# A change to a kernel

A Trainium2 kernel in raw Bass. Each change is traced through the code before it is run; then its result is given, and at the end why.

## The inputs

From the reference program:

~~~python
D_MODEL = 1024
BATCH = 1
SEQ = 512
DEPTH = 1
GRID_W = 64
CTX_LEN = 256
CTX_CHUNK = 64
N_MOD = 6
EPS = 1e-6
HG_HEADS = 8
HG_HEAD_K = 128
HG_HEAD_V = D_MODEL // HG_HEADS
HG_KEY = HG_HEADS * HG_HEAD_K
HG_VAL = HG_HEADS * HG_HEAD_V
GLA_HEADS = 4
GLA_KEY = D_MODEL // 2
GLA_VAL = D_MODEL
GLA_HEAD_K = GLA_KEY // GLA_HEADS
GLA_HEAD_V = GLA_VAL // GLA_HEADS
GLA_GATE_RANK = 16
GLA_GATE_NORMALIZER = 16.0
IN_SIZES = (HG_KEY, HG_KEY, HG_KEY, HG_VAL, HG_VAL,
            GLA_KEY, GLA_KEY, GLA_VAL, GLA_VAL, GLA_GATE_RANK, GLA_GATE_RANK,
            D_MODEL, D_MODEL)
D_IN = 3 * HG_KEY + 2 * HG_VAL + 2 * GLA_KEY + 2 * GLA_VAL + 2 * GLA_GATE_RANK + 2 * D_MODEL
PEER_HEADS = 8
PEER_N_KEYS = 128
PEER_EXPERTS = PEER_N_KEYS * PEER_N_KEYS
PEER_QUERY_DIM = 256
PEER_SUB_DIM = PEER_QUERY_DIM // 2
PEER_TOPK = 16
PEER_BLOCK = 128
DEPTH_2 = 2
N_MIXERS = 2
N_MLA = (DEPTH_2 + 1) // 2
N_SSM = DEPTH_2 // 2
MLA_HEADS = 8
QK_NOPE = 128
QK_ROPE = 64
V_DIM = 128
def setup_inputs(seed=0):
    out = dict(first_inputs(seed))
    for name, value in second_inputs(seed + 1).items():
        if name != "x":
            out[name + "_2"] = value
    return out
def setup_inputs(seed=0):
    import zlib
    import numpy as np
    out = dict(_drawn_inputs(seed))
    spreads = {}
    factors = {'ctx': 3.577,
     'c_ctx': 5.181,
     'ada_b': 3.529,
     'hgrn_norm_g': 4.296,
     'gla_gk_w': 3.053,
     'gla_gk_b': 8.0,
     'gla_norm_g': 5.169,
     'norm_ffn_g': 8.0,
     'peer_wq': 3.45,
     'peer_k1': 3.535,
     'peer_k2': 3.52,
     'peer_u': 3.854,
     'peer_v': 3.451,
     'mla_q_norm_2': 8.0,
     'mla_kv_norm_2': 8.0,
     'ssm_log_dt_2': 61.936,
     'ssm_a_re_2': 64.0,
     'ssm_a_im_2': 56.2,
     'ssm_b_re_2': 64.0,
     'ssm_b_im_2': 64.0,
     'ssm_c_re_2': 64.0,
     'ssm_c_im_2': 64.0,
     'ssm_b_glu_2': 64.0,
     'mlp_b1_2': 8.0,
     'mlp_b2_2': 6.099,
     'mod_mix_b_2': 8.0,
     'mod_ffn_b_2': 5.087,
     'ln_mix_b_2': 3.738,
     'ln_ffn_b_2': 3.894}
    for name, (base, spread) in spreads.items():
        noise = np.random.default_rng([zlib.crc32(name.encode()), seed]).standard_normal(out[name].shape)
        drawn = base * np.exp(spread * noise) if base else spread * noise
        out[name] = jnp.asarray(drawn.astype(out[name].dtype))
    for name, factor in factors.items():
        out[name] = (out[name] * factor).astype(out[name].dtype)
    return out
~~~

## The kernel

This version passes the check below. Parts that the changes do not touch are left out, as marked.

~~~python
import concourse.bass as bass
from concourse import mybir
from contextlib import ExitStack
import math
import numpy as np
F32 = mybir.dt.float32
U32 = mybir.dt.uint32
I32 = mybir.dt.int32
F32R = mybir.dt.float32r
ALU = mybir.AluOpType
ACT = mybir.ActivationFunctionType
AXX = mybir.AxisListType.X
# ... lines 13 to 15 left out
D = 1024
# ... lines 17 to 41 left out
class Steps:
    def __init__(self, eng, sem):
        self.eng, self.sem, self.n, self.turn = eng, sem, 0, 0
# ... lines 45 to 47 left out
    def sync(self, passed=None):
        self.eng.wait_ge(self.sem, self.turn + self.n)
        if passed is not None:
            self.eng.sem_inc(passed, 1)
# ... lines 52 to 54 left out
    def loop(self, n, per, body):
        at = self.n
        with self.eng.Fori(0, n) as i:
            self.turn = i * per if per else 0
            body(i)
        assert self.n - at == per, (self.sem, self.n - at)
        self.n, self.turn = at + per * n, 0
# ... lines 62 to 67 left out
class Phase:
# ... lines 69 to 75 left out
    def sb(self, name, shape, dt=F32):
        return self.ctx.enter_context(self.nc.sbuf_tensor(f"{self.name}_{name}", shape, dt))
    def banks(self, name, n=1):
        return self.ctx.enter_context(self.nc.psum_tensor(f"{self.name}_{name}", [P, n * 512], F32))
    def sems(self, *names):
        out = [self.nc.alloc_semaphore(f"{self.name}_{n}") for n in names]
        SPENT.extend(out)
        return out if len(out) > 1 else out[0]
    def block(self):
        return self.ctx.enter_context(self.nc.Block())
def stream(sp, slots, tiles, n, ready, used):
    r = len(slots)
    for s in range(min(r, n)):
        sp.dma_start(slots[s], tiles(s)).then_inc(ready[s], 16)
    if n > r:
        assert n % r == 0
        with sp.Fori(0, n // r - 1) as i:
            for s in range(r):
                sp.wait_ge(used, i * r + (s + 1))
                sp.dma_start(slots[s], tiles(i * r + (r + s))).then_inc(ready[s], 16)
class Modulation:
    def __init__(self, nc, K, ph, d, first, tiles, R, vecs, ring=None, rows=None, prod=None):
        self.nc, self.K, self.d, self.first, self.tiles, self.vecs = nc, K, d, first, tiles, vecs
        V = len(vecs)
        self.ring = ph.sb("mod_ring", [P, R, D]) if ring is None else ring
        self.rows = ph.sb("c_rows", [P, V, D]) if rows is None else rows
        self.prod = ph.sb("mod_prod", [P, V, D]) if prod is None else prod
        self.ready = ph.sems(*[f"mod_in{i}" for i in range(R)])
        self.rows_in, self.sig, self.silu, self.multiplied, self.summed, self.v = ph.sems(
            "c_rows_in", "c_sigmoid", "c_silu", "mod_multiplied", "mod_summed", "mod_biased")
    def load(self, eng):
        for n, (row, _) in enumerate(self.vecs):
            eng.dma_start(self.rows[:, n, :], self.d["c_rows"][row].partition_broadcast(P)).then_inc(self.rows_in, 16)
        stream(eng, [self.ring[:, s, :] for s in range(self.ring.shape[1])], lambda t: self.d["w_mod"][t + self.first],
               self.tiles, self.ready, self.multiplied)
    def start_act(self, act):
        V = len(self.vecs)
        act.sem_inc(self.summed, V)
        act.wait_ge(self.rows_in, 16 * V)
        self.nc.scalar.activation(self.prod[:], self.rows[:], ACT.Sigmoid).then_inc(self.sig, 1)
    def start_mul(self, eng, V_):
        eng.wait_ge(self.sig, 1)
        V_.tensor_tensor(self.rows[:], self.rows[:], self.prod[:], ALU.mult).then_inc(self.silu, 1)
        eng.wait_ge(self.silu, 1)
    def multiply(self, eng, V_, n, slot, at):
        V = len(self.vecs)
        eng.wait_ge(self.ready[slot], at + 16)
        for u in range(V):
            eng.wait_ge(self.summed, n * V + (u + 1))
            ins = V_.tensor_tensor(self.prod[:, u, :], self.ring[:, slot, :], self.rows[:, u, :], ALU.mult)
            ins.then_inc(self.multiplied if u == V - 1 else self.silu, 1)
    def sum(self, act, n):
        for u, (_, at) in enumerate(self.vecs):
            V = len(self.vecs)
# ... lines 130 to 140 stand in the diff
        st.sync()
        return st
def front(nc, K, d):
    MT, BY_ROWS = 16, 6
    order = [n for pair in zip(range(BY_ROWS, 2 * BY_ROWS), range(BY_ROWS)) for n in pair] + list(range(2 * BY_ROWS, MT))
    with Phase(nc, "front") as ph:
        ring = ph.sb("ring", [P, MT, D])
        small = ph.sb("small", [P, 5, 16])
        cc = ph.sb("c", [P, 2, KT, 2])
        sq = ph.sb("sq", [P, KT, T])
        total = ph.sb("total", [P, T])
        total_c = ph.sb("total_c", [P, TC])
        rows = ph.sb("c_rows", [P, 2, D])
        prod = ph.sb("prod", [P, 2, 2, D])
        rstd = ph.sb("rstd", [P, T])
        rstd_c = ph.sb("rstd_c", [P, TC])
        mod_ps = ph.banks("mod_ps")
        sums = ph.banks("sums")
        sums_c = ph.banks("sums_c")
        ready = ph.sems(*[f"w_ready{n}" for n in range(MT)])
        c_in, vec_in, x_in0, x_in1, ctx_in, lb_in, lb_exp, sig, silu, sq_done, added, sum_done, ln_done, rstd_done, e_done, mod_done, v, g_step = ph.sems(
            "c_in", "vec_in", "x_in0", "x_in1", "ctx_in", "lb_max", "lb_exp", "c_sigmoid", "c_silu", "sq_done", "added", "sum_done", "ln_done",
            "rstd_done", "e_done", "mod_done", "v", "g_step")
        rows_in, rows_sig, rows_silu, multiplied, summed = ph.sems("rows_in", "rows_sigmoid", "rows_silu", "multiplied", "summed")
        block = ph.block()
        H = KT // 2
        @block.sync
        def _(sp):
            sp.dma_start(cc[:, 0], d["c_cols"]).then_inc(c_in, 16)
            for u in range(2):
                sp.dma_start(rows[:, u, :], d["c_rows"][u].partition_broadcast(P)).then_inc(rows_in, 16)
            for i, n in enumerate(order):
                sp.dma_start(ring[:, n, :], d["w_mod" if n < BY_ROWS else "w_mod_in"][n]).then_inc(ready[n], 16)
                if i == 5:
                    sp.dma_start(K.hc[:], d["ctxT"].rearrange("(k p) t -> p k t", p=P)).then_inc(ctx_in, 16)
            sp.wait_ge(e_done, KT)
            for m in range(len(K.hg_ready)):
                sp.dma_start(K.x[:].rearrange("p (r a) t -> p r (a t)", r=4)[:, m, :], d["w_hg"][m]).then_inc(K.hg_ready[m], 16)
        @block.gpsimd
        def _(g):
            st = Steps(g, g_step)
            st.do(nc.gpsimd.memset(K.ones[:], 1.0))
            st.do(nc.gpsimd.memset(K.ident[:], 0.0))
            st.do(nc.gpsimd.memset(K.segf[:], 1.0))
            st.do(nc.gpsimd.memset(K.tri[:], 1.0))
            st.sync()
            st.do(nc.gpsimd.affine_select(out=K.ident[:], in_=K.ident[:], compare_op=ALU.not_equal, fill=1.0,
                                          base=0, pattern=[[-1, P]], channel_multiplier=1))
            st.do(nc.gpsimd.memset(K.segf[:, 0:T + 1:PR], 0.0))
            st.do(nc.gpsimd.affine_select(out=K.tri[:, 0, :], in_=K.tri[:, 0, :], compare_op=ALU.is_ge, fill=0.0,
                                          base=0, pattern=[[1, PR]], channel_multiplier=-1))
# ... lines 192 to 196 left out
        def _(pe):
            M = nc.tensor.matmul
            pe.wait_ge(silu, 1)
            for n in range(BY_ROWS, MT):
# ... lines 201 to 207 left out
                pe.wait_ge(ready[n], 16)
                for k in range(KT):
                    last = M(mod_ps[:, 2 * n:2 * n + 2], ring[:, n, k * P:(k + 1) * P], cc[:, 0, k, :], start=k == 0, stop=k == KT - 1)
            last.then_inc(mod_done, 1)
        @block.scalar
        def _(act):
# ... lines 214 to 221 left out
            A(prod[:, 0], rows[:], ACT.Sigmoid).then_inc(rows_sig, 1)
# ... lines 223 to 230 left out
            def row_sums(n):
                for u, at in enumerate((0, MOD_TILES)):
                    act.wait_ge(multiplied, 2 * n + u + 1)
                    A(prod[:, n % 2, u, :], prod[:, n % 2, u, :], ACT.Copy, accum_out=K.mod[:, at + n:at + n + 1]).then_inc(summed, 1)
# ... lines 235 to 250 left out
        def _(dve):
# ... lines 252 to 260 left out
            V.tensor_tensor(cc[:, 0], cc[:, 0], cc[:, 1], ALU.mult).then_inc(silu, 1)
# ... lines 262 to 267 left out
            V.tensor_tensor(rows[:], rows[:], prod[:, 0], ALU.mult).then_inc(rows_silu, 1)
# ... lines 269 to 276 left out
            def multiply(n):
                dve.wait_ge(ready[n], 16)
                for u in range(2):
                    if n >= 2:
                        dve.wait_ge(summed, 2 * (n - 2) + u + 1)
                    V.tensor_tensor(prod[:, n % 2, u, :], ring[:, n, :], rows[:, u, :], ALU.mult).then_inc(multiplied, 1)
            multiply(0)
            add_squares(0)
            multiply(1)
            multiply(2)
# ... lines 287 to 290 left out
            multiply(3)
            multiply(4)
            multiply(5)
# ... lines 294 to 297 left out
            dve.wait_ge(summed, 2 * BY_ROWS)
            b, g0 = VEC["mod_b"][0], VEC["norm_mix_g"][0]
            ps = mod_ps[:, 0:2 * MT].rearrange("p (n u) -> p u n", u=2)
            for u, at in enumerate((0, MOD_TILES)):
                m, n = K.mod[:, at:at + BY_ROWS], K.mod[:, at + BY_ROWS:at + MT]
# ... lines 303 to 305 left out
            for dst, at in ((K.gs_mix, 8), (K.gs_ctx, MOD_TILES + 8)):
                st.then(V.tensor_scalar(dst[:], K.mod[:, at:at + 8], 1.0, None, ALU.add))
# ... lines 308 to 310 left out
def heads_phase(nc, K, d, name, w_dram, heads, vt, gate_norm, y, scan_scale, lora=False):
# ... lines 312 to 318 left out
    with Phase(nc, name) as ph:
        if hg:
            R = 4
            ring4 = K.x[:].rearrange("p (r a) t -> p r (a t)", r=R)
            ring = [ring4[:, s, :] for s in range(R)]
        else:
            R = 3
            ring_sb = ph.sb("ring", [P, R, KT * P])
            ring = [ring_sb[:, s, :] for s in range(R)]
# ... lines 328 to 365 left out
        ready = K.hg_ready if hg else ph.sems(*[f"w_ready{i}" for i in range(R)])
# ... lines 367 to 385 left out
        def _(sp):
# ... lines 387 to 391 left out
            for m in range(R if hg else 0, heads * NW):
                if m >= R:
                    sp.wait_ge(w_lo, m - R + 1)
                sp.dma_start(ring[m % R], w_dram[m]).then_inc(ready[m % R], 16)
        @block.gpsimd
        def _(g):
            if lora:
                nc.gpsimd.memset(gw[:], 0.0).then_inc(zeroed, 1)
            for m in range(2 if hg else 0, heads * NW):
                g.wait_ge(w_hi, m + 1)
                nc.gpsimd.tensor_tensor(wp[:, m % 2, 1, :], ring[m % R], wp[:, m % 2, 0, :].bitcast(F32),
                                        ALU.subtract).then_inc(w_lo, 1)
        @block.tensor
        def _(pe):
# ... lines 406 to 523 left out
            def product(H, r, pace):
# ... lines 525 to 538 left out
                while not end:
# ... lines 540 to 587 left out
        def _(act):
            A = nc.scalar.activation
            st = Steps(act, a)
            def high(m):
                if m < heads * NW:
                    act.wait_ge(ready[m % R], 16 * (m // R + 1))
                    A(wp[:, m % 2, 0, :], ring[m % R], ACT.Copy).then_inc(w_hi, 1)
            def store(H, r, dst, func=ACT.Copy, done=None, **kw):
                n = role(H, r)
                act.wait_ge(proj_done, n + 1)
                if r in WITH_CTX:
                    ins = A(dst[:, T:N], con(n), func, **kw)
                    if done is not None:
                        ins.then_inc(done, 1)
# ... lines 602 to 744 left out
        def _(dve):
# ... lines 746 to 828 left out
            def finish(h):
                dve.wait_ge(rstd_done, h + 1)
                for u in range(vt):
                    st.then(V.scalar_tensor_tensor(out=osq[:], in0=o_ps[u][:, 0:T], scalar=gate_norm[:, u:u + 1],
                                                   in1=rstd[:], op0=ALU.mult, op1=ALU.mult))
                    if u == 0:
                        dve.wait_ge(sg_ready, h + 1)
                    V.tensor_tensor(y[:, h * vt + u, :], osq[:], sgate[:, u, :], ALU.mult).then_inc(y_done, 1)
                    dve.wait_ge(y_done, h * vt + u + 1)
            if hg:
                def modulated(n):
                    src, gain, shift = ((K.h, K.gs_mix, 0), (K.hc, K.gs_ctx, MOD_TILES))[n // KT]
                    k = n % KT
                    V.tensor_scalar(src[:, k, :], src[:, k, :], gain[:, k:k + 1], K.mod[:, shift + k:shift + k + 1], ALU.mult,
                                    ALU.add).then_inc(h_full, 1)
                def first_low(m):
                    dve.wait_ge(w_hi, m + 1)
                    V.tensor_tensor(wp[:, m, 1, :], ring[m], wp[:, m, 0, :].bitcast(F32), ALU.subtract).then_inc(w_lo, 1)
# ... lines 847 to 860 left out
            for it in range(heads + 2):
# ... lines 862 to 866 left out
                if g is not None:
                    finish(g)
# ... lines 869 to 906 left out
def mix_out(nc, K, d, yp, merged, merged_lo, merged_hi, ring):
    SIG, BRANCH, WO = (0, 2 * KT), (KT, 3 * KT), 4 * KT
    TILES, BANKS, AHEAD, SPARE = 5 * KT, 6, 3, 28
    with Phase(nc, "mix_out") as ph:
        raw, ready = K.out_slots.raw, K.out_slots.ready
        R = WeightSlots.R
# ... lines 913 to 919 left out
        M = Modulation(nc, K, ph, d, 16, 4 * KT, 3, [(0, 16)])
# ... lines 921 to 948 left out
        def _(sp):
            K.out_slots.load_first(sp, source)
            for n in range(R, TILES):
                sp.wait_ge(w_lo, n - R + 1)
                sp.dma_start(raw[:, n % R, :], source(n)).then_inc(ready[n % R], 16)
# ... lines 954 to 957 left out
            ring.load_first(sp)
            sp.wait_ge(x_in, 16)
        @block.gpsimd
        def _(g):
            G = nc.gpsimd
            g.dma_start(M.rows[:, 0, :], d["c_rows"][0].partition_broadcast(P)).then_inc(M.rows_in, 16)
            for s in range(MR):
                g.dma_start(M.ring[:, s, :], d["w_mod"][16 + s]).then_inc(M.ready[s], 16)
            M.start_mul(g, G)
            for n in range(M.tiles):
                M.multiply(g, G, n, n % MR, 16 * (n // MR))
                if n + MR < M.tiles:
                    g.wait_ge(M.multiplied, n + 1)
                    g.dma_start(M.ring[:, n % MR, :], d["w_mod"][16 + n + MR]).then_inc(M.ready[n % MR], 16)
            st = M.finish(g, G)
            g1 = VEC["norm_ffn_g"][0]
            st.then(G.tensor_tensor(K.gs_ffn[:], K.mod[:, 32:40], K.vec[:, g1:g1 + KT], ALU.mult))
# ... lines 975 to 1016 left out
        def _(act):
            A = nc.scalar.activation
            st = Steps(act, a)
            def high(n):
                if n >= TILES:
                    return
                act.wait_ge(ready[n % R], 16 * (n // R + 1))
# ... lines 1024 to 1048 left out
            for half in range(2):
                for k in range(KT):
# ... lines 1051 to 1055 left out
                    M.sum(act, 3 * KT * half + k)
                for k in range(KT):
# ... lines 1058 to 1063 left out
                    if half == 0:
                        M.sum(act, KT + 2 * k)
                        M.sum(act, KT + 2 * k + 1)
# ... lines 1067 to 1077 left out
        def _(dve):
# ... lines 1079 to 1106 left out
            def residual(k):
# ... lines 1108 to 1112 left out
                V.scalar_tensor_tensor(out=K.x[:, k, :], in0=bank(n), scalar=K.mod[:, 16 + k:17 + k], in1=K.x[:, k, :], op0=ALU.mult,
# ... lines 1114 to 1143 left out
def parts_product(nc, out, w, x, ks, start, stop, wait=None):
# ... lines 1145 to 1151 left out
class WeightSlots:
    R = 4
    def __init__(self, nc, stack, name):
        self.raw = stack.enter_context(nc.sbuf_tensor(name, [P, self.R, KT * P], F32))
        self.ready = [nc.alloc_semaphore(f"{name}_ready{i}") for i in range(self.R)]
        self.loaded = 0
        self.ahead = False
    def load_first(self, sp, w):
        for s in range(self.R):
            sp.dma_start(self.raw[:, s, :], w(s)).then_inc(self.ready[s], 16)
# ... lines 1162 to 1168 left out
class PeerRing:
    R = 4
    def __init__(self, nc, raw, d):
        self.d, self.raw = d, raw
        self.ready = [nc.alloc_semaphore(f"peer_raw_in{i}") for i in range(self.R)]
        SPENT.extend(self.ready)
# ... lines 1175 to 1181 left out
    def load(self, sp, p):
        sp.dma_start(self.raw[:, p % self.R, :], self.tile(p)).then_inc(self.ready[p % self.R], 16)
# ... lines 1184 to 1188 left out
def peer(nc, K, d, ring, hp):
    NK, G, R = TOPK, 8, PeerRing.R
# ... lines 1191 to 1199 left out
    with Phase(nc, "peer") as ph:
# ... lines 1201 to 1219 left out
        rows = rows_flat.rearrange("p b (g i) -> p b g i", g=G)
# ... lines 1221 to 1230 left out
        at = [0]
        def part(*shape):
            n = math.prod(shape)
# ... lines 1234 to 1253 left out
        MG = 3
        M = Modulation(nc, K, ph, d, 48, 4 * 24, MG, [(2, 48)],
                       ring=flat[:, 2 * quarter:2 * quarter + MG * D].rearrange("p (s t) -> p s t", s=MG),
                       rows=flat[:, 3 * quarter:3 * quarter + D].rearrange("p (s t) -> p s t", s=1),
                       prod=flat[:, 3 * quarter + D:3 * quarter + 2 * D].rearrange("p (s t) -> p s t", s=1))
# ... lines 1259 to 1290 left out
        assert EARLY + AHEAD + sum(TAILS) + TT * sum(between(g) for g in range(groups)) == U_TILES
        @block.sync
        def _(sp):
# ... lines 1294 to 1305 left out
            for p in range(FRONT):
                sp.wait_ge(w_lo, p + 1)
                ring.load(sp, p + R)
# ... lines 1309 to 1317 left out
            for n in range(V_TILES):
                if n + R < V_TILES:
                    sp.wait_ge(v_lo, n + 1)
                    ring.load(sp, FRONT + n + R)
                if n + 4 < V_TILES:
                    load_pair(n + 4)
            for s in range(R):
                sp.wait_ge(v_lo, V_TILES - R + s + 1)
                sp.dma_start(ring.raw[:, s, :], d["mla_win"][s]).then_inc(K.win_in[s], 16)
        @block.gpsimd
        def _(g):
# ... lines 1329 to 1336 left out
                g.dma_start(few_gate[FEW:P], gate[:, :, HALF:TOPK]).then_inc(few_gate_in, 16)
            def fetch_up(c):
                h, j = divmod(c, HALF)
                if j == 0:
                    g.wait_ge(few_idx_in, 16 * (h + 1))
                if c == 0:
                    g.wait_ge(h_full, KT)
                    g.wait_ge(few_x_done, KT)
                if c >= 8:
                    g.wait_ge(few_dotted, c - (8 if c < 7 * 8 + OWN else OWN) + 1)
                nc.gpsimd.indirect_dma_start(few_slot(c), None, u_rows,
                                             bass.IndirectOffsetOnAxis(ap=few_idx[:, h, j:j + 1], axis=0)).then_inc(few_landed(c)[0], 16)
            def fetch_down(c):
                h, j = divmod(c, HALF)
                if c < OWN:
                    g.wait_ge(few_dotted, CALLS - OWN + c + 1)
                else:
                    g.wait_ge(few_added, c - OWN + 1)
                nc.gpsimd.indirect_dma_start(few_slot(CALLS + c), None, v_rows,
                                             bass.IndirectOffsetOnAxis(ap=few_idx[:, h, j:j + 1], axis=0)).then_inc(few_landed(CALLS + c)[0], 16)
            for p in range(2, FRONT):
                g.wait_ge(w_hi, p + 1)
                nc.gpsimd.tensor_tensor(wp[:, p % 2, 1, :], ring.raw[:, p % R, :], wp[:, p % 2, 0, :].bitcast(F32),
                                        ALU.subtract).then_inc(w_lo, 1)
                h, at = divmod(p - 12, 8)
                if 0 <= h < PEER_H and at == 0:
                    spread_idx(h)
                if 0 <= h < PEER_H - 1 and 2 <= at < 6:
                    fetch_up(8 * h + 2 * (at - 2))
                    fetch_up(8 * h + 2 * (at - 2) + 1)
                if p == 70:
                    for c in range(7 * 8, 7 * 8 + OWN):
                        fetch_up(c)
                if p == 75:
                    for c in range(7 * 8 + OWN, CALLS):
                        fetch_up(c)
                if p == 76:
                    spread_gates()
                for tt in range(TT):
                    tail = 2 * PEER_H + EARLY + AHEAD + sum(TAILS[:tt]) + (tt + 1) * sum(between(g) for g in range(groups))
                    if p == tail - 2:
                        for c in range(16 * tt, 16 * tt + OWN):
                            fetch_down(c)
                    if 1 <= p - tail < 7:
                        c = 16 * tt + OWN + 2 * (p - tail - 1)
                        fetch_down(c)
                        fetch_down(c + 1)
            g.wait_ge(slab_out[2], 16 * TT)
            g.wait_ge(slab_out[3], 16 * TT)
            g.dma_start(M.rows[:, 0, :], d["c_rows"][2].partition_broadcast(P)).then_inc(M.rows_in, 16)
# ... lines 1387 to 1403 stand in the diff
        @block.tensor
        def _(pe):
            def weights(p):
                return lambda a, k: wp[:, p % 2, a, k * P:(k + 1) * P]
            def first_queries():
                pe.wait_ge(w_lo, 2)
                for i, k in enumerate(ORDER):
                    pe.wait_ge(h_lo, i + 1)
                    for s in range(2):
                        last = parts_product(nc, q_ps[:, s * T:(s + 1) * T], weights(s), lambda a, k: hp[:, a, k, :], (k,), i == 0, i == KT - 1)
                        if i == KT - 1:
                            last.then_inc(used, 1)
            def query(h, s):
                p = h * (2 + U_HEAD) + s
                pe.wait_ge(w_lo, p + 1)
                if h:
                    pe.wait_ge(q_stored, 2 * (h - 1) + s + 1)
                last = parts_product(nc, q_ps[:, s * T:(s + 1) * T], weights(p), lambda a, k: hp[:, a, k, :], range(KT), True, True)
                last.then_inc(used, 1)
            def scores(h):
                if h == 0:
                    pe.wait_ge(keys_in, 16)
                for s in range(2):
                    pe.wait_ge(q_stored, 2 * h + s + 1)
                    if h:
                        pe.wait_ge(s_read, 2 * (h - 1) + s + 1)
                    for t in range(TT):
                        last = nc.tensor.matmul(s_ps[:, s * T + t * P:s * T + (t + 1) * P], q_sb[:, s, t * P:(t + 1) * P],
                                                keys[:, s, :], start=True, stop=True)
                    last.then_inc(s_done, 1)
            def up(n):
                p = u_place(n)
                pe.wait_ge(w_lo, p + 1)
                if n >= 2:
                    pe.wait_ge(gelu_done, n - 1)
                parts_product(nc, a_ps[:, n % 2 * T:n % 2 * T + DENSE], weights(p), lambda a, k: hp[:, a, k, FEW:T], range(KT), True,
                              True).then_inc(used, 1)
            def turn_few():
                pe.wait_ge(few_x_done, KT)
                for k in range(KT):
                    last = nc.tensor.transpose(few_ps[:, k * P:(k + 1) * P], few_x[:, k].rearrange("p r t -> p (r t)"), K.ident[:])
                last.then_inc(few_x_turned, 1)
            def gate(g):
                b = g % 2
                pe.wait_ge(rows_done, g + 1)
                pe.wait_ge(cols_done, g + 1)
                if g >= 2:
                    pe.wait_ge(g_stored, g - 1)
                for t in range(G):
                    last = nc.tensor.matmul(g_ps[:, b * 1024 + t * P:b * 1024 + (t + 1) * P], rows[:, b, t, :], cols[:, b, t, :],
# ... lines 1454 to 1519 left out
        def _(act):
            A = nc.scalar.activation
            def high(p):
                act.wait_ge(ring.ready[p % R], 16 * (p // R + 1))
                if p >= 2:
                    act.wait_ge(used, p - 1)
                A(wp[:, p % 2, 0, :], ring.raw[:, p % R, :], ACT.Copy).then_inc(w_hi, 1)
# ... lines 1527 to 1552 left out
            def parts_high(i):
                k = ORDER[i]
                g, b = K.gs_ffn[:, k:k + 1], K.mod[:, 24 + k:25 + k]
                act.wait_ge(e_done, i + 1)
                A(hp[:, 0, k, :], K.h[:, k, :], ACT.Identity, scale=g, bias=b).then_inc(h_hi, 1)
                if i >= 2:
                    act.wait_ge(h_lo, i - 1)
                A(full[:, i % 2, :], K.h[:, k, :], ACT.Identity, scale=g, bias=b).then_inc(h_full, 1)
            def few_rows_of(k):
                A(few_x[:, k], K.h[:, k, 0:FEW].unsqueeze(1).to_broadcast([P, 2, FEW]), ACT.Identity, scale=K.gs_ffn[:, k:k + 1],
                  bias=K.mod[:, 24 + k:25 + k]).then_inc(few_x_done, 1)
            high(0)
            parts_high(0)
            high(1)
            for i in range(1, KT):
                parts_high(i)
            for k in range(KT):
                few_rows_of(k)
            n = 0
            for h in range(PEER_H):
                store_q(h, 0)
                store_q(h, 1)
                for j in range(U_HEAD):
                    up(n + j)
                n += U_HEAD
            for j in range(AHEAD - 2):
                up(n + j)
            n += AHEAD - 2
            act.wait_ge(logit_done, 1)
            A(sel[:, 2], sel[:, 2], ACT.Exp).then_inc(exp_done, 1)
            up(n)
            up(n + 1)
            n += 2
            for tt in range(TT):
                for g in range(groups):
                    gate(tt * groups + g)
                    if tt == 0 and g == 9:
                        act.wait_ge(few_dotted, CALLS)
                        A(few_act[:], few_dot[:], ACT.Gelu).then_inc(few_act_done, 1)
                    if g == groups - 1:
                        act.wait_ge(g_stored, (tt + 1) * groups)
                        for s in range(4):
                            act.dma_start(gates[tt][:, s * quarter:(s + 1) * quarter],
                                          flat[:, s * quarter:(s + 1) * quarter]).then_inc(slab_out[s], 16)
                    if between(g):
                        up(n)
                        n += 1
                for j in range(TAILS[tt]):
                    if n == U_TILES - 1:
                        act_high(0)
                        act_high(1)
# ... lines 1604 to 1619 stand in the diff
            for k in range(KT):
                act.wait_ge(x_done, k + 1)
                A(K.h[:, k, :], K.x[:, k, :], ACT.Square).then_inc(sq_done, 1)
            act.wait_ge(sum_done, 1)
            A(K.h[:, 0, :], o_ps(0), ACT.Ln, scale=1.0 / D, bias=EPS).then_inc(root, 1)
            act.wait_ge(root, 1)
            A(K.h[:, 0, :], K.h[:, 0, :], ACT.Exp, scale=-0.5).then_inc(root, 1)
            act.wait_ge(root, 2)
        @block.vector
        def _(dve):
            V = nc.vector
            st = Steps(dve, v)
            def first_low(p):
                dve.wait_ge(w_hi, p + 1)
                V.tensor_tensor(wp[:, p, 1, :], ring.raw[:, p, :], wp[:, p, 0, :].bitcast(F32), ALU.subtract).then_inc(w_lo, 1)
            def normed(i):
                k = ORDER[i]
                if k == 0:
                    dve.wait_ge(e_done, KT - 1)
                V.tensor_tensor(K.h[:, k, :], K.x[:, k, :], K.h[:, 0, :], ALU.mult).then_inc(e_done, 1)
            def parts_low(i):
                k = ORDER[i]
                dve.wait_ge(h_hi, i + 1)
                dve.wait_ge(h_full, i + 1)
                V.tensor_tensor(hp[:, 1, k, :], full[:, i % 2, :], hp[:, 0, k, :].bitcast(F32), ALU.subtract).then_inc(h_lo, 1)
            normed(0)
            normed(1)
            first_low(0)
            normed(2)
            parts_low(0)
            first_low(1)
            for i in range(1, KT):
                if i + 2 < KT:
                    normed(i + 2)
                parts_low(i)
            dve.wait_ge(cst, 1)
            def top16(src, values, indices, n):
                for t in range(TT):
                    st.do(V.max(values[:, t, 0:8], src(t)))
                st.sync(passed)
                for t in range(TT):
                    st.do(V.max_index(indices[:, t, 0:8], values[:, t, 0:8], src(t)))
                    st.do(V.match_replace(rest[:, t, 0:n], values[:, t, 0:8], src(t), -3.0e38))
                st.sync(passed)
                for t in range(TT):
                    st.do(V.max(values[:, t, 8:16], rest[:, t, 0:n]))
                st.sync(passed)
                for t in range(TT):
                    st.do(V.max_index(indices[:, t, 8:16], values[:, t, 8:16], rest[:, t, 0:n]))
                st.sync()
            def few_dots(cs):
                for c in cs:
# ... lines 1672 to 1674 left out
                    V.scalar_tensor_tensor(out=few_slot(c), in0=few_slot(c), scalar=1.0, in1=few_ps, op0=ALU.mult, op1=ALU.mult,
                                           accum_out=few_dot[:, c:c + 1]).then_inc(few_dotted, 1)
# ... lines 1677 to 1722 left out
            st.then(V.reciprocal(total[:, 1, :], total[:, 0, :]))
            V.tensor_tensor(e, e, total[:, 1, :].unsqueeze(2).to_broadcast([P, TT * PEER_H, NK]), ALU.mult).then_inc(sel_done, 1)
            dve.wait_ge(sel_done, 1)
            st.do(V.tensor_copy(few_gate[0:FEW], sel[0:FEW, 2, 0, :].rearrange("p (h k) -> p h k", k=NK)[:, :, 0:HALF]))
            for w in range(3):
                dve.wait_ge(tr_done, w + 1)
                V.tensor_copy(selt[:, w, :], t_ps[:, w * T:(w + 1) * T]).then_inc(tr_stored, 1)
            dve.wait_ge(tr_stored, 3)
            def one_hot(g):
                b = g % 2
                if g >= 2:
                    dve.wait_ge(g_done, g - 1)
                first = FEW + g * G
                V.tensor_tensor(rows[:, b], iota[:].unsqueeze(1).to_broadcast([P, G, NKEY]),
                                selt[:, 0, first:first + G].unsqueeze(2).to_broadcast([P, G, NKEY]), ALU.is_equal).then_inc(rows_done, 1)
                for t in range(G):
                    one = slice(first + t, first + t + 1)
                    last = V.tensor_scalar(cols[:, b, t, :], iota[:], selt[:, 1, one], selt[:, 2, one], ALU.is_equal, ALU.mult)
                last.then_inc(cols_done, 1)
            for tt in range(TT):
                for g in range(groups):
                    one_hot(tt * groups + g)
                    if tt == 0 and g == 3:
                        few_dots(range(7 * 8, 7 * 8 + OWN))
                    if tt == 0 and g == 8:
                        few_dots(range(7 * 8 + OWN, CALLS))
                    if tt == 0 and g == 11:
                        few_weights()
                few_add(range(16 * tt, 16 * tt + 16))
            dve.wait_ge(few_added, CALLS)
            V.tensor_copy(few_rows[:, 0, :], few_ps).then_inc(few_copied, 1)
            def weigh(n):
                dve.wait_ge(act_in[n % 4], 16 * (n // 4 + 1))
                dve.wait_ge(gate_in[n % 4], 16 * (n // 4 + 1))
                if n == 0:
                    dve.wait_ge(slab_out[1], 16 * TT)
                if n >= 2:
                    dve.wait_ge(p_lo, n - 1)
                V.tensor_tensor(wact[:, n % 2, :], act_in_sb[:, n % 4, :], gate_in_sb[:, n % 4].rearrange("p b t -> p (b t)"),
                                ALU.mult).then_inc(weighted, 1)
            def act_low(n):
                dve.wait_ge(p_hi, n + 1)
                V.tensor_tensor(pp[:, n % 2, 1, :], wact[:, n % 2, :], pp[:, n % 2, 0, :].bitcast(F32), ALU.subtract).then_inc(p_lo, 1)
            def low(n):
                p = FRONT + n
                dve.wait_ge(w_hi, p + 1)
                V.tensor_tensor(wp[:, p % 2, 1, :], ring.raw[:, p % R, :], wp[:, p % 2, 0, :].bitcast(F32), ALU.subtract).then_inc(v_lo, 1)
            weigh(0)
            weigh(1)
            low(0)
# ... lines 1773 to 1782 stand in the diff
                                       in1=K.x[:, k, :], op0=ALU.mult, op1=ALU.add).then_inc(x_done, 1)
            dve.wait_ge(M.v, 1)
            for s in range(4):
                st.do(V.tensor_scalar(K.ops[:, s, :], K.mod[:, 48 + 24 * s + 8:48 + 24 * s + 24], 1.0, None, ALU.add))
            st.sync()
def lay_out_peer(w):
    u = w["peer_u"][0].reshape(NKEY, NKEY, KT, P)
    return {
        "peer_keys": np.ascontiguousarray(np.stack([w["peer_k1"][0].T, w["peer_k2"][0].T], 1)),
        "peer_wq": _tiles(w["peer_wq"][0]),
        "peer_u": np.ascontiguousarray(u.transpose(1, 3, 2, 0)).reshape(NKEY, P, D),
        "peer_u_rows": np.ascontiguousarray(w["peer_u"][0].reshape(NKEY, NKEY, D).transpose(1, 0, 2)).reshape(NKEY * NKEY, D),
        "peer_v": np.ascontiguousarray(w["peer_v"][0].reshape(NKEY, NKEY, D).transpose(1, 0, 2)),
    }
def ffn(nc, K, d, l, hp, out=None, S=None):
    so, sf, sn = 2 * l, 2 * l + 1, 2 * l + 2
    last_ln = out is not None
    HT = FF // P // 2
    GLU = KT if l else 0
    OUT, W1 = GLU, GLU + KT
    W2 = [W1 + HT, W1 + 3 * HT]
    UP = [W1, W1 + 2 * HT]
    NEXT = W1 + 4 * HT
    TILES = NEXT + (0 if last_ln else KT)
    N_UP = [W1, W1 + HT + KT]
    N_DOWN = [W1 + HT, W1 + 2 * HT + KT]
    N_NEXT = W1 + 2 * HT + 2 * KT
    BANKS, AHEAD, GROUP, SPARE = 6, 3, 3, 28
    by_act = [n < GLU or N_UP[0] <= n < N_DOWN[0] or N_UP[1] <= n < N_DOWN[1] for n in range(N_NEXT + KT)]
    b1, b2 = VEC["mlp_b1"][0] + 32 * l, VEC["mlp_b2"][0] + 8 * l
    gains = [(K.vec[:, VEC[f"{n}_g"][0] + 8 * l:VEC[f"{n}_g"][0] + 8 * l + KT], K.vec[:, VEC[f"{n}_b"][0] + 8 * l:VEC[f"{n}_b"][0] + 8 * l + KT])
             for n in ("ln_mix", "ln_ffn")]
    with Phase(nc, f"ffn{l}") as ph:
        raw, ready = K.slots.raw, K.slots.ready
        R = WeightSlots.R
        base = K.slots.loaded // R
        wp = ph.sb("w_parts", [P, 4, 2, KT * P], F32R)
        hidden = ph.sb("hidden", [P, 2, HT, T], F32R)
        sq = ph.sb("sq", [P, 2, T])
        buf = ph.sb("buf", [P, 2, T])
        total = ph.sb("total", [P, T])
        rest = ph.sb("rest", [P, T])
        shift = ph.sb("shift", [P, T])
        rstd = ph.sb("rstd", [P, T])
        gain = ph.sb("gain", [P, 2, KT])
        bias = ph.sb("bias", [P, 2, KT])
        gb2 = ph.sb("gb2", [P, KT])
        tiny = ph.sb("tiny", [P, 1])
        alpha_g = ph.sb("alpha_g", [P, KT])
        ps = ph.banks("ps", BANKS)
        s1 = ph.banks("sum")
# ... lines 1834 to 1841 left out
        if S is not None:
            prm_in, angles_ready, functions_done = ph.sems("prm_in", "angles_ready", "functions_done")
            bc = K.h[:, 0:4, :].rearrange("p a (q c) -> p a q c", c=16)
            ang, ang2, turns = [K.h[:, 4 + i, :].rearrange("p (q s) -> p q s", s=LB) for i in range(3)]
# ... lines 1846 to 1862 left out
        def reads(n):
            return (act_read if by_act[n] else dve_read), sum(x == by_act[n] for x in by_act[:n + 1])
# ... lines 1865 to 1873 left out
        def _(sp):
            if not K.slots.ahead:
                K.slots.load_first(sp, source)
            for m in range(R, TILES):
                sp.wait_ge(w_lo, m - R + 1)
                sp.dma_start(raw[:, m % R, :], source(m)).then_inc(ready[m % R], 16)
# ... lines 1880 to 1962 left out
        def _(eng):
            G = nc.gpsimd
            st = Steps(eng, g)
            for j, s in enumerate((sf, sn)[:1 if last_ln else 2]):
                st.do(G.tensor_tensor(gain[:, j, :], gains[j][0], K.ops[:, s, 0:8], ALU.mult))
                st.then(G.tensor_tensor(bias[:, j, :], gains[j][1], K.ops[:, s, 0:8], ALU.mult))
                st.then(G.tensor_tensor(bias[:, j, :], bias[:, j, :], K.mod[:, 48 + 24 * s:48 + 24 * s + 8], ALU.add))
# ... lines 1970 to 1976 left out
            def add_square(j, k):
                eng.wait_ge(sq_done, j * KT + k + 1)
                if k > 1:
                    eng.wait_ge(sq_added, j * (KT - 2) + k - 1)
                G.tensor_tensor(total[:], sq[:, 0, :] if k == 1 else total[:], sq[:, k % 2, :], ALU.add).then_inc(sq_added, 1)
            for j in range(2):
                eng.wait_ge(*residual_done(j, 1))
                st.then(G.tensor_tensor(total[:], K.x[:, 0, :], K.x[:, 1, :], ALU.add))
                eng.wait_ge(*residual_done(j, 2))
                st.then(G.tensor_tensor(total[:], total[:], K.x[:, 2, :], ALU.add))
                eng.wait_ge(*residual_done(j, 3))
# ... lines 1988 to 1994 left out
                eng.wait_ge(delta_ready, j + 1)
                for k in range(4, KT):
                    G.tensor_tensor(K.h[:, k, :], K.h[:, k, :], rest[:], ALU.subtract).then_inc(z_done, 1)
                if j == 0 or not last_ln:
                    eng.wait_ge(h_lo, (j + 1) * KT)
# ... lines 2000 to 2002 left out
            if not last_ln:
                eng.wait_ge(x_new, 2 * KT)
        @block.scalar
        def _(act):
            A = nc.scalar.activation
            st = Steps(act, a)
            def high(m):
                if m >= TILES:
                    return
                act.wait_ge(ready[m % R], 16 * (base + m // R + 1))
# ... lines 2013 to 2149 left out
        def _(dve):
# ... lines 2151 to 2239 left out
            def angles(x, n, last):
                a, b, t = ang[:, :, 0:n], ang2[:, :, 0:n], turns[:, :, 0:n]
# ... lines 2242 to 2378 left out
    K.slots.ahead = not last_ln
# ... lines 2380 to 2388 left out
        st.then(V.scalar_tensor_tensor(out=ang, in0=n, scalar=-c, in1=ang, op0=ALU.mult, op1=ALU.add))
# ... lines 2390 to 2392 left out
    st.then(V.scalar_tensor_tensor(out=out, in0=n, scalar=-TWO_PI, in1=out, op0=ALU.mult, op1=ALU.add))
    st.then(V.tensor_scalar(out, out, PI_IN, -PI_IN, ALU.min, ALU.max))
QN = 192 ** -0.5
def mla(nc, K, d, hp):
    H, U, W = 8, 8 * TT, 2 * 256 + 128 + 128
    ZT = 5
    with Phase(nc, "mla") as ph:
# ... lines 2400 to 2447 left out
        def _(sp):
# ... lines 2449 to 2453 left out
            for s in range(1, 4):
                sp.wait_ge(*((zw_first, 2) if s == 1 else (zw_lo, s - 1)))
                sp.dma_start(raw[:, s, :], d["mla_wo"][s]).then_inc(K.slots.ready[s], 16)
            sp.wait_ge(zw_lo, ZT - 2)
            sp.dma_start(raw[:, 0, :], d["mla_wo"][0]).then_inc(K.slots.ready[0], 16)
# ... lines 2459 to 2462 left out
        def _(eng):
            G = nc.gpsimd
            st = Steps(eng, g)
            f = VEC["final_g"][0]
            G.tensor_tensor(gain[:], K.ops[:, 0, 0:KT], K.vec[:, f:f + KT], ALU.mult).then_inc(small, 1)
            for t in range(2, ZT):
                eng.wait_ge(zw_hi, t + 1)
                G.tensor_tensor(zw[:, t, 1, :], raw[:, t % 4, :], zw[:, t, 0, :].bitcast(F32), ALU.subtract).then_inc(zw_lo, 1)
            G.memset(big[:], 0.0).then_inc(cst, 1)
            eng.wait_ge(cst, 1)
# ... lines 2473 to 2576 left out
        def _(act):
# ... lines 2578 to 2582 left out
            def normalized(k):
                act.wait_ge(e_done, k + 1)
                shift = K.mod[:, 48 + k:49 + k]
# ... lines 2586 to 2603 left out
            def exp(n):
                w = (n % TT + 1) * P
                act.wait_ge(max_done, n + 1)
                A(prob[:, n % 3, 0:w], prob[:, n % 3, 0:w], ACT.Exp, scale=QN, bias=stat[:, n % 3, 1:2],
                  accum_out=sm[:, n % 3, :]).then_inc(exp_done, 1)
# ... lines 2609 to 2751 left out
    K.slots.ahead = True
# ... lines 2753 to 2771 left out
LB, LA = 16, 8
NST = 32
def ssm_table_memory(nc, stack):
    def table(name, shape):
        return stack.enter_context(nc.sbuf_tensor(name, shape, F32))
    S = Consts()
    S.cp = table("s_cp", [P, 2, NST, SL + 1, 16])
    S.bp = table("s_bp", [P, 2, NST, SL, 16])
    S.cb = table("s_cb", [P, 2, NST, LB])
    S.ca = table("s_ca", [P, 2, NST, LA])
    S.a = table("s_a", [P, 2, NST])
    S.mag = table("s_mag", [P, NST])
    S.du = table("s_du", [P, NST])
    S.steps = table("s_steps", [P, LB])
    return S
def ssm_scan(nc, K, d, S, u, g):
    with Phase(nc, "scan") as ph:
# ... lines 2789 to 2837 left out
        def _(eng):
            st = Steps(eng, gp)
            G = nc.gpsimd
            G.memset(bst[:], 0.0).then_inc(zeroed, 1)
            G.memset(kt[:], 0.0).then_inc(zeroed, 1)
            for i in range(KT):
                b = i % 3
                if i >= 3:
                    eng.wait_ge(rotated, i - 2)
                if i >= 2:
                    eng.wait_ge(scanned, i - 1)
# ... lines 2849 to 2852 left out
                for k, (x, op) in enumerate(((1, ALU.subtract), (0, ALU.add))):
# ... lines 2854 to 2856 left out
                    eng.wait_ge(rot_done, 2 * i + k + 1)
# ... lines 2858 to 2961 left out
        def _(dve):
            V = nc.vector
            st = Steps(dve, v)
            def turn(i):
# ... lines 2966 to 2989 left out
            def finish(i):
                par = i % 2
                dve.wait_ge(y_done, i + 1)
                if i >= 2:
                    dve.wait_ge(g_out[par], 16 * SL * (i // 2))
                for t in range(4):
                    at = t * SC
                    ins = V.scalar_tensor_tensor(out=yb[:, par, at:at + SC], in0=us[:, i * 4 + t, :], scalar=S.du[:, i * 4 + t:i * 4 + t + 1],
                                                 in1=y_ps[:, par * T + at:par * T + at + SC], op0=ALU.mult, op1=ALU.add)
                    if t == 3:
                        ins.then_inc(yb_done, 1)
                    else:
                        st.do(ins)
# ... lines 3003 to 3013 left out
            turn(0)
            for i in range(KT):
                scan(i)
                if i + 1 < KT:
                    turn(i + 1)
                if i:
                    finish(i - 1)
                turn_back(i)
            finish(KT - 1)
            st.sync()
def lay_out_ssm(w):
    order = [k * 4 + t for t in range(4) for k in range(KT)]
    def states(v):
        v = np.asarray(v)
        return np.moveaxis(v.reshape((NST, P) + v.shape[2:])[order], 0, 1)
# ... lines 3029 to 3037 left out
def build(nc, d, out):
    SPENT.clear()
    with ExitStack() as ctx:
        K = Consts()
        K.nc = nc
        def keep(stack, name, shape, dt=F32):
            return stack.enter_context(nc.sbuf_tensor(name, shape, dt))
# ... lines 3045 to 3047 left out
        K.x = keep(ctx, "x", [P, KT, T])
        K.h = keep(ctx, "h", [P, KT, T])
        K.vec = keep(ctx, "vec", [P, NVEC])
        K.mod = keep(ctx, "modv", [P, MOD_TILES + 16])
        K.ops = keep(ctx, "ops", [P, 4, 16])
        K.gs_mix = keep(ctx, "gs_mix", [P, KT])
        K.gs_ctx = keep(ctx, "gs_ctx", [P, KT])
        K.gs_ffn = keep(ctx, "gs_ffn", [P, KT])
        K.ones = keep(ctx, "ones", [P, P])
        K.ident = keep(ctx, "ident", [P, P])
        K.lb = keep(ctx, "lb", [P, 16])
        K.oml = keep(ctx, "oml", [P, 16])
# ... lines 3060 to 3062 left out
        K.win_in = [nc.alloc_semaphore(f"mla_win_in{s}") for s in range(WeightSlots.R)]
        with ExitStack() as mix:
            y_hg, y_gla = K.h, K.x
            K.hp = keep(mix, "h_parts", [P, 2, KT, T], F32R)
            with ExitStack() as scan:
# ... lines 3068 to 3071 left out
                with ExitStack() as first:
                    K.hc = keep(first, "hc", [P, KT, TC])
                    K.tri = keep(first, "tri", [P, 2, PR])
                    K.hg_ready = [nc.alloc_semaphore(f"hgrn_w_ready{m}") for m in range(4)]
# ... lines 3076 to 3080 left out
            ring = PeerRing(nc, K.slots.raw, d)
# ... lines 3082 to 3086 left out
            mix_out(nc, K, d, yp, merged, merged_lo, merged_hi, ring)
        keep(ctx, "slots_memory", [P, WeightSlots.R, KT * P])
        peer(nc, K, d, ring, peer_hp)
# ... lines 3090 to 3099 left out
def _tiles(w):
    k, m = w.shape
# ... lines 3102 to 3104 left out
def lay_out(inp):
# ... lines 3106 to 3126 left out
    a["w_mod"] = np.concatenate([m.T for m in (w["ada_w"][0], w["mod_mix_w_2"][0], w["mod_ffn_w_2"][0],
# ... lines 3128 to 3130 left out
    at = np.cumsum([0, 1024, 1024, 1024, 1024, 1024, 512, 512, 1024, 1024, 16, 16, 1024, 1024])
# ... lines 3132 to 3145 left out
def kernel(**inputs):
# ... lines 3147 to 3150 left out
    d = {n: nc.dram_tensor(f"in_{n}", a.shape, mybir.dt.from_np(a.dtype), kind="ExternalInput").ap() for n, a in arrays.items()}
# ... lines 3152 to 3155 left out
~~~

## The check

Each version is built for the chip and then run in the instruction-level simulator with its race detector on. The run must end, and the outputs must be finite and agree with the reference within bounds. A version can fail by a data race, a semaphore race, a deadlock, NaN or inf, wrong values, a read of memory that it has not written, or a refusal by the build. The simulator fills memory that was never written with NaN and refuses most reads of bytes that still belong to an earlier tile.

## Change 1, to the kernel above

~~~diff
--- before.py
+++ after.py
@@ -130,11 +130,20 @@
             act.wait_ge(*((self.multiplied, n + 1) if u == V - 1 else (self.silu, n + 2)))
             self.nc.scalar.activation(self.prod[:, u, :], self.prod[:, u, :], ACT.Copy,
                                       accum_out=self.K.mod[:, bass.ds(n + at, 1)]).then_inc(self.summed, 1)
-    def finish(self, eng, V_):
+    def dot(self, dve, n):
+        slot, turn = n % self.ring.shape[1], n // self.ring.shape[1]
+        if n == 0:
+            dve.wait_ge(self.silu, 1)
+        dve.wait_ge(self.ready[slot], 16 * (turn + 1))
+        at = self.vecs[0][1] + n
+        self.nc.vector.scalar_tensor_tensor(out=self.ring[:, slot, :], in0=self.ring[:, slot, :], scalar=1.0, in1=self.rows[:, 0, :],
+                                            op0=ALU.mult, op1=ALU.mult,
+                                            accum_out=self.K.mod[:, at:at + 1]).then_inc(self.multiplied, 1)
+    def finish(self, eng, V_, done=None):
         V, n = len(self.vecs), self.tiles
         st = Steps(eng, self.v)
         b = VEC["mod_b"][0] + self.first
-        eng.wait_ge(self.summed, V * (n + 1))
+        eng.wait_ge(*((self.summed, V * (n + 1)) if done is None else (done, n)))
         for _, at in self.vecs:
             m = self.K.mod[:, at:at + n]
             st.do(V_.tensor_tensor(m, m, self.K.vec[:, b:b + n], ALU.add))
@@ -1387,17 +1396,11 @@
             for s in range(MG):
                 g.dma_start(M.ring[:, s, :], d["w_mod"][48 + s]).then_inc(M.ready[s], 16)
             M.start_mul(g, nc.gpsimd)
-            def modulation(i, last):
+            with g.Fori(0, M.tiles // MG - 1) as i:
                 for s in range(MG):
-                    M.multiply(g, nc.gpsimd, i * MG + s, s, i * 16)
-                    if not last:
-                        g.wait_ge(M.multiplied, i * MG + (s + 1))
-                        g.dma_start(M.ring[:, s, :], d["w_mod"][i * MG + (s + 48 + MG)]).then_inc(M.ready[s], 16)
-            turns = M.tiles // MG
-            with g.Fori(0, turns - 1) as i:
-                modulation(i, False)
-            modulation(turns - 1, True)
-            M.finish(g, nc.gpsimd)
+                    g.wait_ge(M.multiplied, i * MG + (s + 1))
+                    g.dma_start(M.ring[:, s, :], d["w_mod"][i * MG + (s + 48 + MG)]).then_inc(M.ready[s], 16)
+            M.finish(g, nc.gpsimd, M.multiplied)
             for k in (0, 2, 4):
                 g.wait_ge(sq_done, k + 2)
                 nc.gpsimd.tensor_tensor(K.h[:, k, :], K.h[:, k, :], K.h[:, k + 1, :], ALU.add).then_inc(paired, 1)
@@ -1604,16 +1607,9 @@
                     up(n)
                     n += 1
             M.start_act(act)
-            m = 0
             for n in range(2, V_TILES):
                 high(FRONT + n)
                 act_high(n)
-                if n % 4 and m < M.tiles:
-                    M.sum(act, m)
-                    m += 1
-            while m < M.tiles:
-                M.sum(act, m)
-                m += 1
             for s in slab_out:
                 act.wait_ge(s, 16 * TT)
             A(iota[:, 0:1], K.ones[:, 0:1], ACT.Ln)
@@ -1773,10 +1769,17 @@
             act_low(0)
             act_low(1)
             low(1)
+            m = 0
             for n in range(2, V_TILES):
                 weigh(n)
                 low(n)
                 act_low(n)
+                if n % 4 and m < M.tiles:
+                    M.dot(dve, m)
+                    m += 1
+            while m < M.tiles:
+                M.dot(dve, m)
+                m += 1
             for k in range(KT):
                 dve.wait_ge(o_done, k + 1)
                 V.scalar_tensor_tensor(out=K.x[:, k, :], in0=o_ps(k), scalar=K.mod[:, 40 + k:41 + k],
~~~

### Trace

1. Hunks in the diff's order.
 - `Modulation.dot` is new: VectorE reads `ring[:, slot, :]` and `rows[:, 0, :]`, overwrites the ring slot, puts a sum in one column of `K.mod`, waits on `silu` and `ready[slot]`, and increments `multiplied`.
 - `finish` gains `done`; when it is given, the wait is `(done, n)` instead of `summed`.
 - The peer GpSimd body drops `multiply`. It now waits on `multiplied`, refills slots, and calls `finish` with `M.multiplied`.
 - The peer ScalarE loop drops every `M.sum` and keeps `M.start_act`.
 - The peer VectorE loop gains `M.dot(dve, m)` when `n % 4` is nonzero, with a closing `while`.

2. Constants. `M = Modulation(nc, K, ph, d, 48, 4 * 24, MG, [(2, 48)]` with `MG = 3` gives first 48, 96 tiles, 3 slots and V = 1. `rows` is [P,1,D] and the target columns are 48 to 143. All three views lie in `flat`: the ring from `2 * quarter`, the rows from `3 * quarter`, and `prod` after the rows. These places are unchanged.

3. Is the new instruction legal? Its form is `scalar_tensor_tensor(... scalar=1.0 ... op0=ALU.mult, op1=ALU.mult, accum_out=...)`. The same instruction form stands in `few_dots`, with `accum_out=few_dot[:, c:c + 1]`. Here the operands are [P,1024], [P,1024] and [P,1024], and the accumulator output is [P,1]. Everything is in SBUF and starts at partition 0. The Trainium skill's page on VectorE warns of a hang when two SBUF inputs start in different quadrants; both start in quadrant 0, so the instruction is not of that kind. Output equals in0 over the same pattern. The two-port modes, which make partial overlap dangerous, are not available with two tensor inputs, and this overlap is exact rather than shifted. That closes the operand question.

4. Does the result mean the same? Before, GpSimd wrote the product to `prod` and ScalarE copied it with `accum_out=self.K.mod[:, bass.ds(n + at, 1)]`. Now the product and the sum along the free dimension come from one instruction, into `at = self.vecs[0][1] + n`: 48 for tile 0, 98 for tile 50, 143 for tile 95. `few_dots` relies on the same reading of the accumulator, a per-partition dot product. Multiplying by 1.0 changes nothing. Only the order of an fp32 sum of 1024 terms may differ, so the values agree.

5. Who writes `rows` before the first dot? GpSimd issues `g.dma_start(M.rows[:, 0, :], ...)` with `rows_in` += 16. ScalarE, in `start_act`, waits for 16 and writes the sigmoid to `prod`, then `sig` becomes 1. GpSimd's `start_mul` waits for it, writes `rows`, and `silu` becomes 1. `dot(0)` waits `self.silu, 1`. With V = 1, `multiply` never incremented `silu`, and nothing else here does, so value 1 means only the SiLU product. Dots 1 to 95 follow dot 0 on the same queue and nothing rewrites `rows`. Closed.

6. Ring slots by hand.
 - The first fill puts tiles 0, 1 and 2 in slots 0, 1 and 2, each `ready` at 16. Dot 0 waits `ready[0]` at 16 and makes `multiplied` 1.
 - `g.Fori(0, 31)`, i = 0, s = 0: waits `multiplied` at 1, then loads `d["w_mod"][51]` (tile 3) into slot 0, making `ready[0]` 32. Dot 3 has slot 0 and turn 1, and waits for 32.
 - Middle, i = 15, s = 1: waits for 47, which is dot 46 (slot 1, turn 15), then loads tile 49. Dot 49 has slot 1 and turn 16, and waits for 272; the fills are the first plus 16, that is 17 × 16 = 272.
 - Last, i = 30, s = 2: waits for 93, which is dot 92 (slot 2), then loads index 30·3 + 2 + 51 = 143, tile 95. Dot 95 waits 16·32 = 512, and slot 2 has had 1 + 31 fills.

 Every count meets its wait.

7. Could a wait be met by the wrong increment? Each `ready[slot]` has one transfer in flight at most: the refill is issued only after `multiplied` reports the dot that waited for the preceding fill. The skill's DMA page warns that two transfers sharing one semaphore can satisfy a wait early; that does not arise. `multiplied` now has VectorE as its only incrementer, in queue order. Dot's in-place write finishes before its increment, so the refill does not meet it. The increment is on the instruction itself rather than on a trailing NOP. Closed.

8. Count of dots. If `V_TILES` is 128 (its definition is left out, but `peer_v` is laid out as 128 tiles), `range(2, 128)` has 126 trips. The multiples of 4 are 4 to 124, 31 of them, so 95 dots happen in the loop and the `while` does dot 95. For another value the `while` still brings m to 96 as long as the condition `m < M.tiles` holds the upper end. No dot is lost or repeated.

9. Does VectorE waiting for the GpSimd stream close a cycle? `dot(0)` comes after `weigh(2)`, `low(2)` and `act_low(2)`. `low(2)` and `act_low(2)` need ScalarE past `start_act`, which needs `rows_in`, which needs GpSimd past `slab_out[2]` and `slab_out[3]`. Those transfers are issued by ScalarE in the gate loop, earlier on its queue. GpSimd's earlier waits on `few_added` belong to `few_add`, which VectorE issues before `weigh(0)`. GpSimd then needs only `sig` and earlier dots. ScalarE's later `high` needs `used` from the tensor engine, fed by VectorE's earlier parts. No edge runs back from GpSimd's refills to a later VectorE instruction. Closed.

10. Removed waits. ScalarE no longer waits on `multiplied`, and GpSimd no longer waits on `summed`. `start_act` still raises `summed` to 1, which no peer instruction now awaits. ScalarE's later writes: `A(iota[:, 0:1], ...)` follows `high`, whose waits go through the tensor engine to VectorE parts made after `one_hot`, and K.h squares wait `x_done`. Neither was resting on `M.sum`. `prod` has no reader after `start_mul`.

11. The end. `finish` waits `multiplied` at 96, so all columns 48 to 143 are written, including the accumulator of dot 95: the increment is attached to the same call, as with `few_dotted`, which ScalarE awaits before reading `few_dot`. GpSimd then adds the bias in place. VectorE meanwhile reads columns 40 to 47, disjoint, and reads 48 onward only after `dve.wait_ge(M.v, 1)`. `finish` does not wait for anything VectorE does after the dots, so that wait is met. `mix_out` calls `M.finish(g, G)` with `done=None` and keeps the wait on `summed`.

12. Is `flat` free when `dot` first writes there? The first access of `dot` to the ring follows `ready[0]` at 16, from a transfer issued after both `slab_out` waits. The layout of the other views of `flat` is left out, but the diff moves none. VectorE's own neighbours, `wact`, `pp` and `wp`, keep their waits.

13. Forecast: it passes. The riskiest new access is the in-place VectorE write to a ring slot that GpSimd then refills, closed by `g.wait_ge(M.multiplied, i * MG + (s + 1))` in one direction and `dve.wait_ge(self.ready[slot], 16 * (turn + 1))` in the other. The remaining doubt lies in the undisplayed layout lines.

Verdict before the run: it passes the check (chance of passing: 90 in 100).

### Result

The version passed the check. It also gave the right result on a Trainium2 chip.

## Why change 1 passed

A near version failed with a data race:

~~~text
RaceCondition: Single-core race (core 0)
WRITE(peer_slab) without proper synchronization with prior op WRITE(peer_slab) which is DVE instruction #2435, but this WRITE is only synchronized with DVE instructions through #2432.
[cut]
~~~

From that version to this one:

~~~diff
--- before.py
+++ after.py
@@ -137,5 +137,5 @@
         dve.wait_ge(self.ready[slot], 16 * (turn + 1))
         at = self.vecs[0][1] + n
-        self.nc.vector.scalar_tensor_tensor(out=self.prod[:, 0, :], in0=self.ring[:, slot, :], scalar=1.0, in1=self.rows[:, 0, :],
+        self.nc.vector.scalar_tensor_tensor(out=self.ring[:, slot, :], in0=self.ring[:, slot, :], scalar=1.0, in1=self.rows[:, 0, :],
                                             op0=ALU.mult, op1=ALU.mult,
                                             accum_out=self.K.mod[:, at:at + 1]).then_inc(self.multiplied, 1)
~~~

The place most easily broken is the elementwise output, a full row that nobody wants: only `accum_out` matters. Successive dots need separate destinations, or a wait or an explicit drain between them. Here `out=self.ring[:, slot, :]` rotates over three slots. Before dot n + 3 writes a slot again, GpSimd has passed `g.wait_ge(M.multiplied, i * MG + (s + 1))`, refilled the slot, and raised `ready`, for which `dve.wait_ge(self.ready[slot], 16 * (turn + 1))` waits. Each accumulator column is written once by a dot.

The near version wrote every dot to `self.prod[:, 0, :]`. Its message reports two writes to `peer_slab`, the earlier being DVE #2435, with ordering only through #2432. The later write is not named. Likely the pair is dot 94 and dot 95, taking `V_TILES` as 128: after `act_low(127)` and dot 94, the `while` issues dot 95 with nothing between. Its wait on `ready[2]` vouches for dot 92, and `act_low(127)`'s wait on `p_hi` likely vouches for `weigh(127)`, but neither covers dot 94. In this version those two dots write slots 1 and 2.

The rule, that the race detector does not take queue order alone as ordering two VectorE writes to the same bytes, comes from the message.

The trace in hindsight. The forecast was right. Steps 6 and 7 decided it: the slot arithmetic and the pairing of `multiplied` with `ready`, which order every reuse of a destination. Recounted, 31 refill turns, 272 for dot 49, 512 for dot 95 and 95 dots inside the loop all hold. The trace did not compare the destinations of back-to-back dots, the point on which the near version failed, though its slot count covers it. Step 8 took `V_TILES` as 128 and step 12 rested on the undisplayed layout of `flat`; the pass settles the doubt about that layout for this check.

To carry over. When an instruction is kept only for its accumulator, check where its unwanted elementwise output goes: two issued back to back on VectorE need distinct bytes, or a semaphore wait that covers the first or an explicit drain between them, as queue order alone did not satisfy the race detector here.
